# A change to a kernel

A Trainium2 kernel in Tile for eight cores. Each change is traced through the code before it is run; then its result is given, and at the end why.

## The inputs

From the reference program:

~~~python
D_MODEL = 2048
BATCH = 1
SEQ = 256
DEPTH = 1
CHUNK = 64
HEAD_DIM = 128
D_MIX = D_MODEL
W_A = 6 * HEAD_DIM
W_B = 6 * HEAD_DIM
N_POOL_GROUPS = 4
POOL_WINDOWS = (2, 4, 8, 16)
G_C = HEAD_DIM
W_C = N_POOL_GROUPS * G_C
D_IN_TOT = 3 * W_A + 2 * W_B + W_C
K_SHORT = 3
K_CONFORMER = 31
K_FFN = 3
D_FF = 5632
RMS_EPS = 1e-6
LN_EPS = 1e-5
kernel_name = "hybrid_conv_pool_streaming_trunk"
_drawn_inputs = setup_float32
def setup_float32(seed: int = 0) -> dict:
    key = jax.random.key(0)
    ks = jax.random.split(key, 20)
    f32 = jnp.float32
    nrm = lambda k, shape, scale: jax.random.normal(k, shape, f32) * scale
    gain = lambda k, shape: 1.0 + 0.05 * jax.random.normal(k, shape, f32)
    return {
        "x": jax.random.normal(ks[0], (BATCH, SEQ, D_MODEL), f32),
        "norm_mix_pre": gain(ks[1], (DEPTH, D_MODEL)),
        "norm_mix_post": gain(ks[2], (DEPTH, D_MODEL)),
        "norm_ffn_pre": gain(ks[3], (DEPTH, D_MODEL)),
        "norm_ffn_post": gain(ks[4], (DEPTH, D_MODEL)),
        "w_in": nrm(ks[5], (DEPTH, D_MODEL, D_IN_TOT), D_MODEL ** -0.5),
        "conv_a_w": nrm(ks[6], (DEPTH, K_SHORT, W_A), K_SHORT ** -0.5),
        "conv_b_w": nrm(ks[7], (DEPTH, K_CONFORMER, W_B), K_CONFORMER ** -0.5),
        "conv_b_bias": nrm(ks[8], (DEPTH, W_B), 0.01),
        "ln_b_gain": gain(ks[9], (DEPTH, W_B)),
        "ln_b_bias": nrm(ks[10], (DEPTH, W_B), 0.01),
        "pool_w": nrm(ks[11], (DEPTH, N_POOL_GROUPS, G_C, G_C), G_C ** -0.5),
        "pool_scale": 1.0 + 0.1 * jax.random.normal(ks[12], (DEPTH, W_C), f32),
        "w_out": nrm(ks[13], (DEPTH, D_MIX, D_MODEL), D_MIX ** -0.5),
        "w_up": nrm(ks[14], (DEPTH, D_MODEL, 2 * D_FF), D_MODEL ** -0.5),
        "conv_ffn_w": nrm(ks[15], (DEPTH, K_FFN, 2 * D_FF), K_FFN ** -0.5),
        "conv_ffn_bias": nrm(ks[16], (DEPTH, 2 * D_FF), 0.01),
        "w_down": nrm(ks[17], (DEPTH, D_FF, D_MODEL), D_FF ** -0.5),
    }
def setup_float32(seed=0):
    import zlib
    import numpy as np
    out = dict(_drawn_inputs(seed))
    spreads = {}
    factors = {'conv_b_bias': 6.861, 'ln_b_gain': 2.693, 'ln_b_bias': 22.232, 'conv_ffn_bias': 6.916}
    for name, (base, spread) in spreads.items():
        noise = np.random.default_rng([zlib.crc32(name.encode()), seed]).standard_normal(out[name].shape)
        drawn = base * np.exp(spread * noise) if base else spread * noise
        out[name] = __import__('jax').numpy.asarray(drawn.astype(out[name].dtype))
    for name, factor in factors.items():
        out[name] = (out[name] * factor).astype(out[name].dtype)
    return out
def setup_inputs():
    return {k: jnp.asarray(v).astype(jnp.bfloat16) for k, v in setup_float32(0).items()}
~~~

## The kernel

This version passes the check below.

~~~python
import ml_dtypes
import numpy as np
import concourse.bass as bass
from concourse import mybir
from concourse.masks import make_identity
BF = mybir.dt.bfloat16
F32 = mybir.dt.float32
ACTF = mybir.ActivationFunctionType
ALU = mybir.AluOpType
G = [list(range(8))]
ALL = ("core_a", "core_b", "hbm")
AG = "R p f -> S p R f"
def input_shard_spec():
    return {
        "w_out": (None, None, ALL),
        "w_down": (None, ALL, None),
        "norm_mix_post": (None, ALL),
        "conv_a_w": (None, None, ALL),
        "conv_b_w": (None, None, ALL),
        "conv_b_bias": (None, ALL),
        "ln_b_gain": (None, ALL),
        "ln_b_bias": (None, ALL),
    }
def tables():
    win = (2, 4, 8, 16)
    band = np.zeros((8, 128, 272), np.float32)
    tok = np.arange(256)
    for r in range(8):
        w = win[r // 2]
        d = tok[None, :] - tok[:, None]
        full = ((d >= 0) & (d < w)) / np.minimum(tok + 1, w)[None, :] - (d == 0)
        band[r, :, 0:144] = full[0:128, 0:144]
        band[r, :, 144:272] = full[128:256, 128:256]
    m = np.arange(128)[None, :]
    k = np.arange(128)[:, None]
    mask = (k // 8 == m // 8) / 2048.0
    selg = (np.arange(8)[:, None] == m % 8)
    eye = np.eye(128).astype(ml_dtypes.bfloat16)
    return eye, band.reshape(1024, 272).astype(ml_dtypes.bfloat16), mask.astype(np.float32), selg.astype(np.float32)
N_DVE_TAPS = 6
def kernel(tc, ins, outs):
    nc = tc.nc
    ET = mybir.EngineType
    with (
        tc.sbuf_pool(name="sb", bufs=1) as sb,
        tc.sbuf_pool(name="tmp", bufs=3) as tp,
        tc.psum_pool(name="ps", bufs=1) as ps,
        tc.manual_schedule(engines={ET.SP, ET.PE, ET.DVE, ET.Activation}),
    ):
        body(tc, nc, ins, outs[0], sb, tp, ps)
def body(tc, nc, ins, out, sb, tp, ps):
    eye_np, band_np, mask_np, selg_np = tables()
    eye_d = nc.inline_tensor(eye_np, name="eye_c")
    band_d = nc.inline_tensor(band_np, name="band_c")
    mask_d = nc.inline_tensor(mask_np, name="mask_tok")
    selg_d = nc.inline_tensor(selg_np, name="sel_gain")
    mm, dma, tr = nc.tensor.matmul, nc.sync.dma_start, nc.tensor.transpose
    act_, tt, ts = nc.scalar.activation, nc.vector.tensor_tensor, nc.vector.tensor_scalar
    stt, vcopy = nc.vector.scalar_tensor_tensor, nc.vector.tensor_copy
    MUL, ADD, SUB = ALU.mult, ALU.add, ALU.subtract
    TS = [slice(0, 128), slice(128, 256)]
    def bank(i, shape, dtype=F32, name="pb"):
        return ps.tile(shape, dtype, name=name, tag=f"bank{i}")
    def tile(shape, dtype, name, tag=None):
        return sb.tile(shape, dtype, name=name, tag=tag or name)
    def exchange(stream, *moves):
        with tc.collective(replica_groups=G, shared_outs=[d for d, _, _ in moves], sems=1, stream=stream) as cc:
            (recv,) = cc.sems
            n = 0
            for d, src, pat in moves:
                n += cc.remote_dma_broadcast_einops(d, src, remote_sem=recv, **pat)
            cc.wait_inc(recv, n, acquire=[d for d, _, _ in moves])
    GATHER = dict(repeat=AG)
    gate = [None]
    def after(d, first):
        tc.add_manual_dep(d.ins, first.ins.name,
                          mybir.DependencyInfo(mybir.DependencyClass.Sync, mybir.DependencyReason.DATA),
                          reason="order work that is not urgent behind work that is")
    def load(out, in_):
        d = dma(out=out, in_=in_)
        if gate[0] is not None:
            after(d, gate[0])
            gate[0] = None
        return d
    def powm(dst, v, eps=None):
        n = v.shape[-1]
        if eps is not None:
            e = tp.tile([128, 2], F32, name="pe")
            ts(e[:, 0:n], v, eps, None, ADD)
            v = e[:, 0:n]
        return nc.gpsimd.tensor_tensor(dst, v, half[:, 0:n], ALU.pow)
    x_in = ins["x"][0]
    w_in = ins["w_in"][0].rearrange("(k p) c -> p k c", p=128)
    x_sb = tile([128, 2, 2048], BF, "x_sb", "xbig")
    ident = tile([128, 128], BF, "ident")
    vrb = tile([32, 96], BF, "vrb")
    for T in range(2):
        for h in range(2):
            load(out=x_sb[:, T, 1024 * h:1024 * h + 1024], in_=x_in[TS[T], 1024 * h:1024 * h + 1024])
    pid = nc.sync.partition_id()
    pidv = nc.vector.partition_id()
    ones = tile([128, 128], BF, "ones")
    nc.vector.memset(ones[:], 1.0)
    VAL, GATE, CG, V, B, C = range(6)
    wi = [tile([128, 16, 64 if i == C else 96], BF, f"wi{i}", f"ws{i}") for i in range(6)]
    def load_in(i, off):
        for h in range(2):
            load(out=wi[i][:, 8 * h:8 * h + 8, :], in_=w_in[:, 8 * h:8 * h + 8, bass.ds(pid * 96 + off, 96)])
    base16 = tile([128, 16], BF, "base16")
    sel = tile([128, 8, 128], BF, "sel")
    vr0 = tile([16, 128], BF, "vr0")
    vr1 = tile([28, 128], BF, "vr1")
    nc.vector.memset(vr1[:], 0.0)
    nc.scalar.dma_start(out=ident[:], in_=eye_d[:, :])
    nc.scalar.dma_start(out=vr0[:], in_=ins["norm_mix_pre"][0].rearrange("(k p) -> k p", p=128))
    nc.scalar.dma_start(out=vrb[0:31, :], in_=ins["conv_b_w"][0])
    nc.gpsimd.dma_start(out=vrb[31:32, :], in_=ins["conv_b_bias"][:, :])
    w_out = ins["w_out"][0]
    woc = tile([128, 4, 256], BF, "woc")
    pw = tile([128, 4, 128], BF, "pw")
    wo = tile([128, 8, 2, 256], BF, "wo")
    band = tile([128, 272], BF, "band")
    load_in(VAL, 2304)
    load_in(GATE, 3072)
    load_in(CG, 768)
    load_in(V, 1536)
    load(out=pw[:], in_=ins["pool_w"][0].rearrange("g c d -> (g c) d").rearrange("(p j) d -> p j d", j=4))
    load(out=band[:], in_=band_d[bass.ds(pid * 128, 128), :])
    load(out=wi[C][:], in_=w_in[:, :, bass.ds(pid * 64 + 3840, 64)])
    w_up = ins["w_up"][0].rearrange("(r j p) c -> p j r c", p=128, j=2)
    wu = tile([128, 16, 2, 640], BF, "wu")
    def load_up(c0, c1, ns):
        for n in ns:
            for g in range(2):
                load(out=wu[:, n:n + 2, g, c0:c1],
                     in_=w_up[:, n // 8, n % 8:n % 8 + 2, bass.ds(pid * 704 + g * 5632 + c0, c1 - c0)])
    dum = tile([1, 1], F32, "dum")
    act_(dum[:], ones[0:1, 0:1], ACTF.Silu)
    def warm(n, b=7):
        wm = bank(b, [128, 128], name="wm")
        for _ in range(n):
            mm(wm[:], ones[:], ones[:], start=True, stop=True)
    warm(12)
    for dst, src in ((vr1[18:19, 0:96], ins["ln_b_gain"][:, :]),
                     (vr1[19:20, 0:96], ins["ln_b_bias"][:, :]),
                     (vr1[21:24, 0:96], ins["conv_a_w"][0]),
                     (vr1[0:16, :], ins["norm_ffn_pre"][0].rearrange("(k p) -> k p", p=128)),
                     (vr1[16:18, :], ins["norm_mix_post"][0].rearrange("(k p) -> k p", p=128)),
                     (vr1[24:28, :], ins["pool_scale"][0].rearrange("(k p) -> k p", p=128))):
        nc.gpsimd.dma_start(out=dst, in_=src)
    ident32 = tile([128, 128], F32, "ident32")
    vcopy(ident32[:], ident[:])
    ones32 = tile([128, 128], F32, "ones32")
    nc.vector.memset(ones32[:], 1.0)
    mean1 = tile([128, 1], BF, "mean1")
    nc.vector.memset(mean1[:], 1.0 / 2048)
    half = tile([128, 2], F32, "half")
    nc.vector.memset(half[:], -0.5)
    epsv = tile([128, 8], F32, "epsv")
    nc.vector.memset(epsv[:], 1e-6 / 8)
    eps = tile([128, 1], F32, "eps")
    nc.vector.memset(eps[:], 1e-6)
    cB = tile([96, 286], BF, "cB")
    nc.vector.memset(cB[:, 0:30], 0.0)
    cA = tile([96, 258], BF, "cA")
    nc.vector.memset(cA[:, 0:2], 0.0)
    xT = tile([128, 16, 256], BF, "xT")
    xg = tile([128, 16, 256], BF, "xg", "xgh")
    g0 = tile([128, 16], BF, "g0")
    ssx = tile([128, 2], F32, "ssx")
    r1 = tile([128, 2], F32, "r1")
    wBf = tile([96, 31], F32, "wBf")
    wB = tile([96, 31], BF, "wB")
    dB = tile([96, 31, 96], BF, "dB")
    nd = N_DVE_TAPS
    ss4 = tile([128, 2, 2], F32, "ss4")
    def build_dB(j0, j1):
        return nc.gpsimd.tensor_tensor(
            dB[:, j0:j1, :], ident[0:96, 0:96].unsqueeze(1).broadcast_to([96, j1 - j0, 96]),
            wB[:, j0:j1].unsqueeze(2).broadcast_to([96, j1 - j0, 96]), MUL)
    jx = tile([128, 1024], BF, "jx", "rc0")
    pts = []
    cbb = tile([96, 1], F32, "cbb")
    r1h = tile([128, 2], F32, "r1h")
    r1q = tile([128, 2], F32, "r1q")
    for T in range(2):
        for h in range(2):
            ks = slice(8 * h, 8 * h + 8)
            act_(jx[:], x_sb[:, T, 1024 * h:1024 * h + 1024], ACTF.Square, scale=2048 ** -0.5,
                 accum_out=ss4[:, T, h:h + 1])
            pt = bank(2 * T + h, [128, 8, 128], BF, name=f"pt{T}{h}")
            for i in range(8):
                k = 8 * h + i
                tr(pt[:, i, :], x_sb[:, T, 128 * k:128 * k + 128], ident[:])
            pts.append((ks, T, pt))
            if T == 0 and h == 0:
                pv0 = bank(6, [128, 16], BF, name="pv0")
                tr(pv0[:], vr0[:], ident[0:16, 0:16])
                vcopy(g0[:], pv0[:])
            if T == 1 and h == 0:
                pvb = bank(7, [96, 32], BF, name="pvb")
                tr(pvb[:], vrb[:], ident[0:32, 0:32])
                ts(wBf[:], pvb[:, 0:31], 0.5, None, MUL)
                vcopy(cbb[:], pvb[:, 31:32])
                vcopy(wB[:], wBf[:])
                build_dB(nd, 15)
                b2 = build_dB(15, 23)
            tt(xg[:, ks, TS[T]], pt[:], g0[:, ks].unsqueeze(2).broadcast_to([128, 8, 128]), MUL)
    nc.vector.scalar_tensor_tensor(ssx[:], ss4[:, :, 0], 1e-6, ss4[:, :, 1], ADD, ADD)
    pw_r1 = powm(r1[:], ssx[:])
    b3 = build_dB(23, 31)
    after(b2, pw_r1)
    after(b3, b2)
    ts(r1h[:], r1[:], 0.5, None, MUL)
    tt(r1q[:], r1[:], r1[:], MUL)
    def copy_x(some):
        for ks, T, pt in some:
            act_(xT[:, ks, TS[T]], pt[:], ACTF.Copy)
    copy_x(pts[:2])
    def mm_in(i, p, T, ks=range(16), first=True):
        for k in ks:
            mm(p, xg[:, k, TS[T]], wi[i][:, k, :], start=(first and k == 0), stop=(k == 15), skip_group_check=True)
    p_val = [bank(4 + T, [128, 96], name=f"p_val{T}") for T in range(2)]
    p_gate = [bank(6 + T, [128, 96], name=f"p_gate{T}") for T in range(2)]
    p_gt = [bank(T, [96, 128], BF, name=f"p_gt{T}") for T in range(2)]
    p_c = bank(4, [128, 2, 96], name="p_c")
    glu = [tile([128, 96], BF, f"glu{T}") for T in range(2)]
    vs = [tile([128, 96], F32, f"vs{T}") for T in range(2)]
    th = [tile([128, 96], F32, f"th{T}") for T in range(2)]
    H = (range(8), range(8, 16))
    warm(4, 7)
    mm_in(VAL, p_val[0][:], 0)
    mm_in(VAL, p_val[1][:], 1)
    mm_in(GATE, p_gate[0][:], 0)
    mm_in(GATE, p_gate[1][:], 1)
    for T in range(2):
        ts(vs[T][:], p_val[T][:], r1[:, T:T + 1], None, MUL)
    for T in range(2):
        act_(th[T][:], p_gate[T][:], ACTF.Tanh, scale=r1h[:, T:T + 1])
    for T in range(2):
        stt(glu[T][:], th[T][:], 1.0, vs[T][:], ADD, MUL)
        tr(p_gt[T][:], glu[T][:], ident[:])
        act_(cB[:, 30 + 128 * T:158 + 128 * T], p_gt[T][:], ACTF.Copy)
        if T == 0:
            mm_in(CG, p_c[:, 0, :], 0, H[0])
            mm_in(CG, p_c[:, 1, :], 1, H[0], False)
    pv1 = bank(5, [128, 28], BF, name="pv1")
    tr(pv1[:], vr1[:], ident[0:28, 0:28])
    copy_x(pts[2:])
    acc = tile([96, 256], F32, "acc")
    for T, j in [(0, 0)] + [(t, j + 1 - t) for j in range(nd - 1) for t in (0, 1)] + [(1, nd - 1)]:
        o = 128 * T + j
        if j == 0:
            ts(acc[:, TS[T]], cB[:, o:o + 128], wBf[:, 0:1], cbb[:], MUL, ADD)
        else:
            stt(acc[:, TS[T]], cB[:, o:o + 128], wBf[:, j:j + 1], acc[:, TS[T]], MUL, ADD)
    p_cb = [bank(6 + T, [96, 128], name=f"p_cb{T}") for T in range(2)]
    for T in range(2):
        for j in range(nd, 31):
            o = 128 * T + j
            mm(p_cb[T][:], dB[:, j, :], cB[:, o:o + 128], start=(j == nd), stop=(j == 30))
    yb = tile([96, 256], BF, "yb")
    sqb = tile([96, 256], BF, "sqb")
    p_st = bank(2, [128, 4], name="p_st")
    p_yt = [bank(T, [128, 96], BF, name=f"p_yt{T}") for T in range(2)]
    p_v = bank(5, [128, 2, 96], name="p_v")
    stb = tile([128, 4], F32, "stb")
    stb_all = tile([128, 8, 4], F32, "stb_all")
    vc = tile([128, 28], F32, "vc")
    lng, lnb = vc[0:96, 18:19], vc[0:96, 19:20]
    dA = tile([96, 3, 96], BF, "dA")
    p_pw = bank(3, [128, 4, 128], BF, name="p_pw")
    pwT = tile([128, 4, 128], BF, "pwT")
    for g in range(4):
        tr(p_pw[:, g, :], pw[:, g, :], ident[:])
    mm_in(CG, p_c[:, 0, :], 0, H[1], False)
    for T in range(2):
        tt(yb[:, TS[T]], p_cb[T][:], acc[:, TS[T]], ADD)
        act_(sqb[:, TS[T]], yb[:, TS[T]], ACTF.Square)
        if T == 0:
            vcopy(vc[:], pv1[:])
        else:
            for j in range(3):
                ts(dA[:, j, :], ident[0:96, 0:96], vc[:, 21 + j:22 + j][0:96], None, MUL)
        tr(p_yt[T][:], yb[:, TS[T]], ident[0:96, 0:96])
        mm(p_st[:, 2 * T:2 * T + 1], yb[:, TS[T]], ones[0:96, 0:1], start=(T == 0), stop=True, skip_group_check=True)
        last = mm(p_st[:, 2 * T + 1:2 * T + 2], sqb[:, TS[T]], ones[0:96, 0:1], start=False, stop=True,
                  skip_group_check=True)
        if T == 0:
            mm_in(CG, p_c[:, 1, :], 1, H[1], False)
    vcopy(stb[:], p_st[:])
    exchange("sb", (stb_all[:], stb[:], GATHER))
    load(out=woc[:], in_=w_out[1536:2048, :].rearrange("(g p) c -> p g c", p=128))
    gate[0] = last
    load(out=wi[B][:, 0:8, :], in_=w_in[:, 0:8, bass.ds(pid * 96, 96)])
    load(out=wi[B][:, 8:16, :], in_=w_in[:, 8:16, bass.ds(pid * 96, 96)])
    load(out=wo[0:96, :, 1, :], in_=w_out[768:1536, :].rearrange("(r p) c -> p r c", p=96))
    act_(pwT[:].rearrange("d g (c j) -> d j g c", j=4), p_pw[:].rearrange("d j (g c) -> d j g c", g=4), ACTF.Copy)
    cs = tile([128, 2, 96], F32, "cs")
    for T in range(2):
        act_(cs[:, T, :], p_c[:, T, :], ACTF.Copy, scale=r1q[:, T:T + 1])
    p_u = bank(7, [128, 2, 64], name="p_u")
    for T in range(2):
        mm_in(C, p_u[:, T, :], T, range(16), T == 0)
    uT = tile([128, 2, 64], BF, "uT")
    for T in range(2):
        act_(uT[:, T, :], p_u[:, T, :], ACTF.Copy, scale=r1[:, T:T + 1])
    wosc = tile([128, 4, 256], BF, "wosc")
    for g in range(4):
        ts(wosc[:, g, :], woc[:, g, :], vc[:, 24 + g:25 + g], None, MUL)
    wpo = tile([128, 4, 256], BF, "wpo")
    p_ws = []
    for i, b in ((0, 2), (1, 3)):
        p_w = bank(b, [128, 2, 256], name=f"p_w{i}")
        for g in range(2):
            mm(p_w[:, g, :], pwT[:, 2 * i + g, :], wosc[:, 2 * i + g, :], start=(g == 0), stop=True,
               skip_group_check=True)
        p_ws.append(p_w)
    act_(wpo[:, 0:2, :], p_ws[0][:], ACTF.Copy)
    st4 = tile([128, 4], F32, "st4")
    nc.vector.tensor_reduce(st4[:], stb_all[:].rearrange("p r s -> p s r"), mybir.AxisListType.X, ADD)
    ms = tile([128, 2], F32, "ms")
    ts(ms[:], st4[:, 0:4:2], 1.0 / 768, None, MUL)
    e2 = tile([128, 2], F32, "e2")
    ts(e2[:], st4[:, 1:4:2], 1.0 / 768, 1e-5, MUL, ADD)
    m2 = tile([128, 2], F32, "m2")
    tt(m2[:], ms[:], ms[:], MUL)
    var = tile([128, 2], F32, "var")
    tt(var[:], e2[:], m2[:], SUB)
    rl = tile([128, 2], F32, "rl")
    powm(rl[:], var[:])
    vcopy(wpo[:, 2:4, :], p_ws[1][:])
    gown = tile([128, 2], F32, "gown")
    vcopy(gown[:], vc[:, bass.ds(pidv * 2, 2)])
    gpg = tile([128, 2], F32, "gpg")
    tt(gpg[:], gown[:], vc[:, 16:18], MUL)
    xg2 = tile([128, 16, 256], BF, "xg2", "xbig")
    def scale_x(ns):
        for n in ns:
            k = 2 * (n % 8) + n // 8
            ts(xg2[:, n, :], xT[:, k, :], vc[:, k:k + 1], None, MUL)
    mm_in(V, p_v[:, 0, :], 0)
    yA = tile([128, 256], BF, "yA")
    yB = tile([128, 256], BF, "yB")
    p_po = bank(7, [64, 256], name="p_po")
    mm(p_po[:, 0:144], uT[:, 0, :], band[:, 0:144], start=True, stop=False, skip_group_check=True)
    mm(p_po[:, 128:256], uT[:, 1, :], band[:, 144:272], start=False, stop=True, skip_group_check=True)
    act_(yB[96:128, :], p_po[32:64, :], ACTF.Copy)
    def load_pool(j):
        for e in range(2):
            q = 64 * e + 32 * j
            load(out=wo[96:128, e:8:2, j, :], in_=wpo[q:q + 32, :, :])
    load_pool(1)
    mm_in(V, p_v[:, 1, :], 1, H[0], False)
    p_b = [bank(3 if T else 6, [128, 96], name=f"p_b{T}") for T in range(2)]
    p_bt = [bank(7 if T else 4, [96, 128], BF, name=f"p_bt{T}") for T in range(2)]
    bt = [tile([128, 96], BF, f"bt{T}") for T in range(2)]
    yns, yB_all, yA_all = [], [], []
    for T in range(2):
        yn = tp.tile([128, 96], BF, name="yn")
        ts(yn[:], p_yt[T][:], ms[:, T:T + 1], rl[:, T:T + 1], SUB, MUL)
        yns.append(yn)
    cvt = tile([128, 2, 96], BF, "cvt")
    p_yn = [bank(T, [96, 128], BF, name=f"p_yn{T}") for T in range(2)]
    for T in range(2):
        tr(p_yn[T][:], yns[T][:], ident[:])
        if T == 0:
            mm_in(V, p_v[:, 1, :], 1, H[1], False)
            tt(cvt[:], p_v[:], cs[:], MUL)
    for T in range(2):
        mm_in(B, p_b[T][:], T, H[0])
    p_cv = bank(4, [96, 256], BF, name="p_cv")
    for T in range(2):
        tr(p_cv[:, TS[T]], cvt[:, T, :], ident[:])
    for T in range(2):
        silu = act_(yB[0:96, TS[T]], p_yn[T][:], ACTF.Silu, scale=lng, bias=lnb)
        yB_all.append(tile([128, 8, 128], BF, f"yB_all{T}", f"ryB{T}"))
        exchange(f"yb{T}", (yB_all[T][:], yB[:, TS[T]], GATHER))
    gate[0] = silu
    load(out=wo[0:96, :, 0, :], in_=w_out[0:768, :].rearrange("(r p) c -> p r c", p=96))
    load_pool(0)
    act_(cA[:, 2:258], p_cv[:], ACTF.Copy)
    act_(yA[96:128, :], p_po[0:32, :], ACTF.Copy)
    scale_x(range(0, 7))
    for T in range(2):
        mm_in(B, p_b[T][:], T, H[1], False)
        act_(bt[T][:], p_b[T][:], ACTF.Copy, scale=r1[:, T:T + 1])
        if T == 1:
            cvs = tile([96, 256], F32, "cvs")
            p_ca = bank(5, [96, 256], name="p_ca")
            for j in range(3):
                mm(p_ca[:], dA[:, j, :], cA[:, j:j + 256], start=(j == 0), stop=(j == 2))
            tr(p_bt[0][:], bt[0][:], ident[:])
    warm(4, 0)
    act_(cvs[:], p_ca[:], ACTF.Copy)
    tr(p_bt[1][:], bt[1][:], ident[:])
    act_(dum[:], bt[1][0:1, 0:1], ACTF.Sqrt, scale=0.0, bias=eps[0:1, :])
    for T in range(2):
        last = tt(yA[0:96, TS[T]], p_bt[T][:], cvs[:, TS[T]], MUL)
        ya = tile([128, 8, 128], BF, f"yA_all{T}", f"ryA{T}")
        exchange(f"ya{T}", (ya[:], yA[:, TS[T]], GATHER))
        yA_all.append(ya)
    scale_x(range(7, 16))
    cf = tile([4, 2, 704], BF, "cf")
    cfw = ins["conv_ffn_w"][0].rearrange("j (g c) -> j g c", g=2)
    cfb = ins["conv_ffn_bias"].rearrange("j (g c) -> j g c", g=2)
    load(out=cf[0:3, :, :], in_=cfw[:, :, bass.ds(pid * 704, 704)])
    load(out=cf[3:4, :, :], in_=cfb[:, :, bass.ds(pid * 704, 704)])
    selg32 = tile([8, 128], F32, "selg32")
    load(out=selg32[:], in_=selg_d[:, :])
    grow = tile([8, 256], BF, "grow")
    load(out=grow[:], in_=ins["norm_ffn_post"][0].rearrange("(u f) -> u f", f=256))
    gate[0] = last
    load_up(0, 256, range(0, 6, 2))
    xTo = tile([128, 2, 256], BF, "xTo")
    act = tile([128, 6, 256], BF, "act", "dB")
    wd = [tile([128, 2048], BF, f"wd{k}", f"ws{k}") for k in range(6)]
    p_z = [bank(2 + T, [128, 2, 128], name=f"p_z{T}") for T in range(2)]
    def mm_out(half_, T, j, rs):
        yall = yB_all if half_ else yA_all
        for r in rs:
            mm(p_z[T][:, j, :], wo[:, r, half_, 128 * j:128 * j + 128], yall[T][:, r, :],
               start=(half_ == 1 and r == 0 and j == 0), stop=(half_ == 0 and r == 7), skip_group_check=True)
    warm(4, 0)
    for half_, T, j in ((1, 0, 0), (1, 0, 1), (1, 1, 0), (1, 1, 1), (0, 0, 0), (0, 0, 1)):
        mm_out(half_, T, j, range(8))
    gz = tile([128, 2, 2, 128], BF, "gz")
    zsend = tile([128, 2, 2, 128], BF, "zsend")
    sqz = tile([128, 2, 2, 128], BF, "sqz")
    z_all, sz_all = [], []
    rz = tile([128, 2], F32, "rz")
    rzb = [tile([128, 128], BF, f"rzb{T}") for T in range(2)]
    dzs = []
    between = []
    def row_scale(T, meanwhile=None):
        st = tile([128, 1], F32, f"szs{T}")
        jk8 = tp.tile([128, 8], F32, name="jk8")
        stt(jk8[:], sz_all[T][:].rearrange("p r s -> p (r s)"), 1.0, epsv[:], MUL, ADD, accum_out=st[:])
        sv = tile([128, 1], F32, f"sv{T}")
        act_(sv[:], st[:], ACTF.Sqrt)
        if meanwhile:
            between.append(meanwhile())
        nc.vector.reciprocal(rz[:, T:T + 1], sv[:])
    def row_diag(T):
        dz = tp.tile([128, 128], BF, name="dz")
        ts(dz[:], ident[:], rz[:, T:T + 1], None, MUL)
        dzs.append(dz)
    def row_bcast(T):
        p_r = bank(6 + T, [128, 128], name=f"p_r{T}")
        mm(p_r[:], ones[:], dzs[T][:], start=True, stop=True)
        vcopy(rzb[T][:], p_r[:])
    for T in range(2):
        z_all.append([tile([128, 8, 128], BF, f"z_all{T}{j}") for j in range(2)])
        sz_all.append(tile([128, 8, 1], F32, f"stz_all{T}"))
        act_(sqz[:, T], p_z[T][:], ACTF.Square)
        if T == 0:
            mm_out(0, 1, 0, range(7))
        else:
            row_diag(0)
            warm(8, 1)
            for j in range(2):
                last = act_(zsend[:, T, j, :], p_z[T][:, j, :], ACTF.Copy, scale=gpg[:, j:j + 1])
        p_s = bank(5, [128, 1], name=f"p_s{T}")
        stz = tile([128, 1], F32, f"stz{T}")
        for j in range(2):
            mm(p_s[:], sqz[:, T, j, :], mean1[:], start=(j == 0), stop=(j == 1))
        vcopy(stz[:], p_s[:])
        if T:
            row_bcast(0)
        if T == 0:
            ts(zsend[:, T, 0, :], p_z[T][:, 0, :], gpg[:, 0:1], None, MUL)
            gate[0] = act_(zsend[:, T, 1, :], p_z[T][:, 1, :], ACTF.Copy, scale=gpg[:, 1:2])
            load_up(0, 256, range(6, 8, 2))
            mm_out(0, 1, 0, range(7, 8))
            mm_out(0, 1, 1, range(8))
        sm = (sz_all[T][:], stz[:], GATHER)
        zm = [(z_all[T][j][:], zsend[:, T, j, :], GATHER) for j in range(2)]
        if T == 0:
            exchange("sz0", sm)
            for j in range(2):
                exchange(f"z0{j}", zm[j])
            vcopy(xTo[:], xT[:, bass.ds(pidv * 2, 2), :])
            selg = tile([8, 128], BF, "selg")
            vcopy(selg[:], selg32[:])
            with nc.allow_low_precision("zeros and ones"):
                nc.vector.tensor_reduce(base16[:], ident[:].rearrange("p (r a) -> p a r", a=16),
                                        mybir.AxisListType.X, ADD)
            row_scale(0)
        else:
            exchange("sz1", sm)
            exchange("z1", *zm)
            for t in (act[64:128, 5, :], wd[5][64:128, :], sel[:]):
                after(nc.gpsimd.memset(t, 0.0), last)
    gate[0] = last
    load_up(0, 256, range(8, 16, 2))
    load_up(256, 640, range(0, 16, 2))
    wuc = tile([128, 16, 128], BF, "wuc", "xT")
    for j in range(2):
        for g in range(2):
            load(out=wuc[:, 8 * j:8 * j + 8, 64 * g:64 * g + 64],
                 in_=w_up[:, j, :, bass.ds(pid * 704 + g * 5632 + 640, 64)])
    xo = tile([128, 2, 256], BF, "xo", "pw")
    xf = x_in.rearrange("t (u f) -> (t u) f", f=256)
    for T in range(2):
        load(out=xo[:, T, :], in_=xf[bass.ds(pid * 128 + T * 1024, 128), :])
    mask = tile([128, 128], F32, "mask")
    load(out=mask[:], in_=mask_d[:, :])
    w_dn = ins["w_down"][0]
    for k in range(6):
        kp = 128 if k < 5 else 64
        load(out=wd[k][0:kp, :], in_=w_dn[128 * k:128 * k + kp, :])
    sq2 = tile([128, 2, 2, 2, 128], BF, "sq2", "woc")
    for T in range(2):
        for j in range(2):
            act_(gz[:, T, j, :], p_z[T][:, j, :], ACTF.Copy, scale=vc[:, 16 + j:17 + j])
        act_(sq2[:, T, 0], gz[:, T], ACTF.Square)
    p_s2 = bank(5, [128, 4], name="p_s2")
    st2 = tile([128, 4], F32, "st2")
    st2_all = tile([128, 8, 4], F32, "st2_all")
    h = tile([128, 16, 256], BF, "h", "xgh")
    p_up = {i: bank(i, [128, 2, 256], name=f"p_up{i}") for i in range(2)}
    def up_mm(i, n, t0, t1, first):
        rhs = h[:, n, t0:t1]
        if i < 5:
            for g in range(2):
                mm(p_up[i][:, g, t0:t1], wu[:, n, g, 128 * i:128 * i + 128], rhs,
                   start=(first and g == 0), stop=(n == 15), skip_group_check=True)
        else:
            mm(p_up[i][:, 0, t0:t1], wuc[:, n, :], rhs, start=first, stop=(n == 15), skip_group_check=True)
    def make_hz(T, n0, n1):
        hz = tp.tile([128, 4, 128], BF, name="hz")
        j = n0 // 8
        tt(hz[:, 0:n1 - n0, :], z_all[T][j][:, n0 - 8 * j:n1 - 8 * j, :],
           rzb[T][:].unsqueeze(1).broadcast_to([128, n1 - n0, 128]), MUL)
        return T, n0, n1, hz
    def add_x(T, n0, n1, hz):
        tt(h[:, n0:n1, TS[T]], hz[:, 0:n1 - n0, :], xg2[:, n0:n1, TS[T]], ADD)
    def make_h(*blocks):
        for b in [make_hz(*b) for b in blocks]:
            add_x(*b)
    def up_block(T, ns):
        for n in ns:
            for i in range(2):
                up_mm(i, n, 128 * T, 128 * T + 128, T == 0 and n == 0)
    warm(12, 1)
    make_h((0, 0, 2), (0, 2, 4))
    up_block(0, range(0, 4))
    make_h((0, 4, 8))
    up_block(0, range(4, 6))
    row_scale(1, lambda: make_hz(0, 8, 12))
    act_(dum[:], ones[0:1, 0:1], ACTF.Silu)
    row_diag(1)
    add_x(*between[0])
    row_bcast(1)
    up_block(0, range(6, 8))
    p_cw = bank(4, [128, 11, 4], BF, name="p_cw")
    for i in range(5):
        for g in range(2):
            tr(p_cw[:, 2 * i + g, :], cf[:, g, 128 * i:128 * i + 128], ident[0:4, 0:4])
    for g in range(2):
        tr(p_cw[64 * g:64 * g + 64, 10, :], cf[:, g, 640:704], ident[0:4, 0:4])
    cw = tile([128, 11, 4], F32, "cw")
    act_(cw[:], p_cw[:], ACTF.Copy)
    p_g = bank(2, [128, 256], name="p_g")
    mm(p_g[:], selg[:], grow[:], start=True, stop=True)
    gpost = tile([128, 256], F32, "gpost")
    act_(gpost[:], p_g[:], ACTF.Copy)
    warm(2, 3)
    up_block(0, range(8, 10))
    make_h((1, 0, 4))
    for T in range(2):
        tt(sq2[:, T, 1], gz[:, T], xTo[:, :, TS[T]], MUL)
    up_block(1, range(0, 4))
    for T in range(2):
        for q in range(2):
            for j in range(2):
                mm(p_s2[:, 2 * q + T:2 * q + T + 1], sq2[:, T, q, j, :], mean1[:],
                   start=(T == 0 and q == 0 and j == 0), stop=(j == 1), skip_group_check=True)
    make_h((1, 4, 8))
    sent = vcopy(st2[:], p_s2[:])
    exchange("s2", (st2_all[:], st2[:], GATHER))
    up_block(0, range(10, 12))
    up_block(1, range(4, 8))
    make_h((0, 12, 16), (1, 8, 12))
    make_h((1, 12, 16))
    up_block(0, range(12, 16))
    up_block(1, range(8, 16))
    for u in range(8):
        after(nc.gpsimd.tensor_copy(sel[:, u, u::8], base16[:]), sent)
    x2 = tile([128, 2, 256], F32, "x2", "wosc")
    zos, zts = [], []
    for T in range(2):
        gzr = tp.tile([128, 2, 128], BF, name="gzr")
        tt(gzr[:], gz[:, T], rzb[T][:].unsqueeze(1).broadcast_to([128, 2, 128]), MUL)
        p_zt = bank(7 - T, [128, 256], BF, name=f"p_zt{T}")
        for j in range(2):
            tr(p_zt[:, 128 * j:128 * j + 128], gzr[:, j, :], ident[:])
        zt = tile([128, 256], BF, f"zt{T}")
        act_(zt[:], p_zt[:], ACTF.Copy)
        zts.append(zt)
        zos.append(tile([128, 256], BF, f"zo{T}"))
    exchange("zo", *[(zos[T][:], zts[T][:], dict(rearrange="R (S a) f -> S (a R) f")) for T in range(2)])
    t4 = tile([128, 4], F32, "t4")
    nc.vector.tensor_reduce(t4[:], st2_all[:].rearrange("p r s -> p s r"), mybir.AxisListType.X, ADD)
    q1 = tile([128, 2], F32, "q1")
    tt(q1[:], t4[:, 0:2], rz[:], MUL)
    stt(q1[:], t4[:, 2:4], 2.0, q1[:], MUL, ADD)
    tt(q1[:], q1[:], rz[:], MUL)
    tt(q1[:], q1[:], ssx[:], ADD)
    rx = tile([128, 2], F32, "rx")
    powm(rx[:], q1[:])
    dx = tile([128, 2, 128], BF, "dx")
    for T in range(2):
        ts(dx[:, T, :], ident[:], rx[:, T:T + 1], None, MUL)
    def gate_a(i):
        u = []
        p = p_up[i]
        for g in range(2 if i < 5 else 1):
            ci = 2 * i + g
            us = tp.tile([128, 256], BF, name=f"us{g}")
            c = tp.tile([128, 256], F32, name=f"cv{g}")
            tt(us[:], p[:, g, :], rxb[:], MUL)
            act_(c[:], us[:], ACTF.Identity, scale=cw[:, ci, 2:3], bias=cw[:, ci, 3:4])
            u.append((us, c, ci))
        return u
    def gate_b(i, u):
        for d in (1, 2):
            for us, c, ci in u:
                stt(c[:, d:256], us[:, 0:256 - d], cw[:, ci, 2 - d:3 - d], c[:, d:256], MUL, ADD)
        kp = 128 if i < 5 else 64
        sg = tp.tile([128, 256], BF, name="sg")
        act_(sg[0:kp, :], u[0][1][0:kp, :], ACTF.Silu)
        return sg
    def gate_c(i, u, sg):
        if i < 5:
            nc.gpsimd.tensor_tensor(act[:, i, :], sg[:], u[1][1][:], MUL)
        else:
            tt(act[0:64, 5, :], sg[0:64, :], u[0][1][64:128, :], MUL)
    for i in range(2, 6):
        p_up[i] = bank(i, [128, 2, 256], name=f"p_up{i}")
        for n in range(16):
            up_mm(i, n, 0, 256, n == 0)
            if i == 2 and n == 5:
                p_x = bank(6, [128, 256], name="p_x")
                mm(p_x[:], ones[:], dx[:].rearrange("p t f -> p (t f)"), start=True, stop=True)
                rxb = tile([128, 256], F32, "rxb")
                act_(rxb[:], p_x[:], ACTF.Copy)
    pend = None
    for i in range(6):
        u = gate_a(i)
        if pend is not None:
            gate_c(*pend)
        pend = (i, u, gate_b(i, u))
    for T in range(2):
        tt(x2[:, T, :], zos[T][:], xo[:, T, :], ADD)
    gate_c(*pend)
    act_(dum[:], act[0:1, 5, 255:256], ACTF.Sqrt, scale=0.0, bias=eps[0:1, :])
    banks = [[6, 7, 0, 1], [2, 3, 4, 5]]
    oa = tile([128, 2, 8, 256], BF, "oa", "xgh")
    recvs = []
    pds = {}
    def down(T, c, ks):
        for k in ks:
            mm(pds[T, c][:], act[:, k, TS[T]], wd[k][:, 512 * c:512 * c + 512], start=(k == 0), stop=(k == 5))
    lastz = [None]
    def evac(T, u, src, eng=None):
        zs = tile([128, 256], BF, f"zs{T}{u}", f"zs{u}")
        lastz[0] = act_(zs[:], src, ACTF.Copy) if u % 2 == 0 or T == 1 and u not in (3, 5) else vcopy(zs[:], src)
        return u, zs
    def send(T, c):
        return [evac(T, 2 * c + v, pds[T, c][:, 256 * v:256 * v + 256]) for v in range(2)]
    pzs, sss, fos = {}, {}, {}
    def sum_up(T):
        if T == 0:
            pz = tile([128, 256], F32, "pz0")
            nc.vector.tensor_reduce(pz[:], recvs[T][:].rearrange("p r f -> p f r"), mybir.AxisListType.X, ADD)
        else:
            pz = bank(6, [128, 256], name=f"pz{T}")
            for u in range(8):
                mm(pz[:], sel[:, u, :], recvs[1][u // 7][:, u % 7, :], start=(u == 0), stop=(u == 7))
        ss = tile([128, 1], F32, f"ss{T}")
        jk = tile([128, 256], BF, f"jk{T}")
        act_(jk[:], pz[:], ACTF.Square, accum_out=ss[:])
        fo = tile([128, 256], F32, f"fo{T}")
        tt(fo[:], pz[:], gpost[:], MUL)
        sss[T], fos[T] = ss, fo
    def normed(T):
        pq = bank(0, [128, 1], name=f"pq{T}")
        mm(pq[:], mask[:], sss[T][:], start=True, stop=True)
        rv = tile([128, 1], F32, f"rv{T}")
        act_(rv[:], pq[:], ACTF.Sqrt, bias=eps[:])
        ro = tile([128, 1], F32, f"ro{T}")
        nc.vector.reciprocal(ro[:], rv[:])
        og = tile([128, 256], BF, f"og{T}")
        stt(og[:], fos[T][:], ro[:], x2[:, T, :], MUL, ADD)
        return og
    def store(T, p0, p1):
        return nc.sync.dma_start(
            out=out[0][128 * T:128 * T + 128, :].rearrange("(r a) (u f) -> (a u) r f", r=8, f=256)[p0:p1],
            in_=oa[p0:p1, T])
    def send_all(T, zz, cc, recv):
        n = 0
        for u, zs in zz:
            if T == 0:
                dst, pat = recvs[0][u::8, :, :], "R (S a) f -> S a R f"
            else:
                dst, pat = recvs[1][u // 7][:, u % 7, :], "R (S a) f -> S (R a) f"
            n += cc.remote_dma_broadcast_einops(dst, zs[:], remote_sem=recv, rearrange=pat)
        return n
    for T in range(2):
        recvs.append(tile([128, 8, 256], BF, "recv0", "rc0") if T == 0 else
                     [tile([128, 7, 256], BF, "recv1a", "rc1"), tile([128, 1, 256], BF, "recv1b")])
        for c in range(4):
            pds[T, c] = bank(banks[T][c], [128, 512], name=f"p_dn{T}{c}")
        if T == 0:
            for c in range(4):
                down(0, c, range(4))
            with tc.collective(replica_groups=G, shared_outs=[recvs[0][:]], sems=1, stream="dn0") as cc:
                (recv,) = cc.sems
                tot = 0
                for c in range(4):
                    down(0, c, (4, 5))
                    tot += send_all(0, send(0, c), cc, recv)
                cc.wait_inc(recv, tot, acquire=[recvs[0][:]])
    down(1, 0, range(6))
    early = send(1, 0)
    sum_up(0)
    down(1, 1, range(6))
    early += send(1, 1)
    with tc.collective(replica_groups=G, shared_outs=[t[:] for t in recvs[1]], sems=2, stream="dn1") as cc:
        recv, recvb = cc.sems
        tot = send_all(1, early, cc, recv)
        down(1, 2, range(6))
        tot += send_all(1, send(1, 2), cc, recv)
        for v, p in ((0, pds[1, 3]), (1, bank(7, [128, 512], name="p_dn14"))):
            for k in range(6):
                o = 1536 + 256 * v
                mm(p[:, 0:256], act[:, k, TS[1]], wd[k][:, o:o + 256], start=(k == 0), stop=(k == 5))
            zz = [evac(1, 6 + v, p[:, 0:256], nc.scalar)]
            if v == 0:
                og = normed(0)
                tot += send_all(1, zz, cc, recv)
            else:
                totb = send_all(1, zz, cc, recvb)
        cc.wait_inc(recv, tot, acquire=[recvs[1][0][:]])
        cc.wait_inc(recvb, totb, acquire=[recvs[1][1][:]])
    for q in range(2):
        exchange(f"oa0{q}", (oa[64 * q:64 * q + 64, 0], og[64 * q:64 * q + 64, :], GATHER))
    warm(6, 1)
    for q in range(2):
        store(0, 64 * q, 64 * q + 64)
    sum_up(1)
    og = normed(1)
    for q in range(4):
        exchange(f"oa1{q}", (oa[32 * q:32 * q + 32, 1], og[32 * q:32 * q + 32, :], GATHER))
    for q in range(4):
        store(1, 32 * q, 32 * q + 32)
~~~

## The check

Each version is built for the chip and then run in the instruction-level simulator with its race detector on. The run must end, and the outputs must be finite and agree with the reference within bounds. A version can fail by a data race, a semaphore race, a deadlock, NaN or inf, wrong values, a read of memory that it has not written, or a refusal by the build. The simulator fills memory that was never written with NaN and refuses most reads of bytes that still belong to an earlier tile. Tile gives a tile its slot at its first write; tiles of one tag take their slots in the order in which the code first writes them, while other ready work may be reordered; a deadlock over slots is found when the kernel is built.

## Change 1, to the kernel above

~~~diff
--- before.py
+++ after.py
@@ -1,5 +1,6 @@
 import ml_dtypes
 import numpy as np
+from concourse.libnrt import ArmIdentity, get_dma_mask_from_physical
 import concourse.bass as bass
 from concourse import mybir
 from concourse.masks import make_identity
@@ -48,12 +49,20 @@
         tc.manual_schedule(engines={ET.SP, ET.PE, ET.DVE, ET.Activation}),
     ):
         body(tc, nc, ins, outs[0], sb, tp, ps)
+def chip_ranks(arm):
+    first = int(arm) // 8 * 8
+    by_rank = {}
+    for k in range(first, first + 8):
+        a = ArmIdentity(k, n=512)
+        by_rank[a.logical % 8] = a
+    return [by_rank[r] for r in range(8)]
 def body(tc, nc, ins, out, sb, tp, ps):
     eye_np, band_np, mask_np, selg_np = tables()
     eye_d = nc.inline_tensor(eye_np, name="eye_c")
     band_d = nc.inline_tensor(band_np, name="band_c")
     mask_d = nc.inline_tensor(mask_np, name="mask_tok")
     selg_d = nc.inline_tensor(selg_np, name="sel_gain")
+    ET = mybir.EngineType
     mm, dma, tr = nc.tensor.matmul, nc.sync.dma_start, nc.tensor.transpose
     act_, tt, ts = nc.scalar.activation, nc.vector.tensor_tensor, nc.vector.tensor_scalar
     stt, vcopy = nc.vector.scalar_tensor_tensor, nc.vector.tensor_copy
@@ -744,14 +753,23 @@
                 totb = send_all(1, zz, cc, recvb)
         cc.wait_inc(recv, tot, acquire=[recvs[1][0][:]])
         cc.wait_inc(recvb, totb, acquire=[recvs[1][1][:]])
-    for q in range(2):
-        exchange(f"oa0{q}", (oa[64 * q:64 * q + 64, 0], og[64 * q:64 * q + 64, :], GATHER))
+    def gather(T, og):
+        with tc.collective(replica_groups=G, shared_outs=[oa[:, T]], sems=1, stream=f"oa{T}") as cc:
+            (recv,) = cc.sems
+            for arm in tc.SwitchCoreId([ET.Pool], n=512):
+                ranks = chip_ranks(arm)
+                masks = [get_dma_mask_from_physical(int(a) % 128, int(ranks[0]) % 128) for a in ranks]
+                me = arm.logical % 8
+                cc.remote_dma(oa[:, T, me, :], og[:], remote_sem=recv, pid=ranks[0].pa.pnc,
+                              routing_id=ranks[0].pa.rid, dma_engine_mask=masks[me])
+                if me == 0:
+                    cc.wait_inc(recv, sum(bin(m).count("1") for m in masks), acquire=[oa[:, T]])
+    gather(0, og)
     warm(6, 1)
     for q in range(2):
         store(0, 64 * q, 64 * q + 64)
     sum_up(1)
     og = normed(1)
-    for q in range(4):
-        exchange(f"oa1{q}", (oa[32 * q:32 * q + 32, 1], og[32 * q:32 * q + 32, :], GATHER))
+    gather(1, og)
     for q in range(4):
         store(1, 32 * q, 32 * q + 32)
~~~

### Trace

1. The diff, hunk by hunk.
   - Hunk 1 imports `ArmIdentity` and `get_dma_mask_from_physical`. No memory is touched.
   - Hunk 2 adds `chip_ranks(arm)`, a list of eight arms of one chip ordered by `logical % 8`, and defines `ET` in `body`.
   - Hunk 3a removes the two `oa0{q}` broadcasts (64 partitions each) and adds `gather(T, og)`: one collective per T, one semaphore `recv`, stream `oa{T}`, destination `oa[:, T, me, :]`, source `og[:]`, target `ranks[0]`, and a wait only under `if me == 0`.
   - Hunk 3b removes the four `oa1{q}` broadcasts (32 partitions each) and calls `gather(1, og)`. All six `store` calls stay.

2. Names and helper. `ET` inside `body` is bound before `gather` uses `ET.Pool`. `chip_ranks`: for arm 0, `first` is 0 and k runs 0 to 7. For arm 13, `first` is 8 and k runs 8 to 15. For arm 511, `first` is 504. Each group gives eight entries if `a.logical % 8` is a permutation of 0..7 within the chip; a collision would raise a KeyError while building. The definition of `ArmIdentity` is not printed, so no fault is taken from it.

3. Shapes of the moved data. `og` is `[128, 256]` BF. `oa` is `[128, 2, 8, 256]`, so `oa[:, T, me, :]` is `[128, 256]`, and at `me` = 0, 3, 7 it covers byte offsets 0, 1536, 3584 inside T's 4096-byte half. The former pattern `R p f -> S p R f` put rank R's block in the same place, `oa[p, T, R, f]`. On rank 0 the eight blocks fill the whole half. Layout question for rank 0: closed by this equality.

4. Is the count right on rank 0? `masks[r]` is the engine mask for rank r sending to rank 0, and sender `me` passes `dma_engine_mask=masks[me]`. Rank 0 waits for the sum of set bits over the eight masks, its own included. Each sender executes one `remote_dma`. If each engine in the mask posts one increment, the sum equals what arrives. The Trainium skill's DMA page says that each participating engine's last descriptor increments the semaphore, which agrees with the form of this count; the remote builder's own lines are left out. All arrivals are needed to meet the full sum, so there is no early pass.

5. Does rank 0 order its store behind the arrivals? `cc.wait_inc(recv, ..., acquire=[oa[:, T]])` is on Pool inside the arm, and the acquire names the half that `store(T, ...)` reads with `in_=oa[p0:p1, T]`. T=0 and T=1 have separate streams and semaphores and separate 4 KiB halves. Rank 0's stores are therefore behind complete data.

6. Does a sender overwrite rank 0's slot early? `oa` has tag `xgh`, the slot of `xg` and then `h`. `h` is last read by `up_mm`. The collective still lists `shared_outs=[oa[:, T]]`, as the removed `exchange` did for its slices. Furthermore a sender reaches `gather(0, og)` only after `normed(0)`, which needs `sum_up(0)` and thus `act` slices from every core's up phase, rank 0's included, and `act` is computed after rank 0's matmuls on `h`. That closes the overwrite on rank 0.

7. `og` for T=0 and T=1 are distinct tiles, named `og0` and `og1` with `bufs=1`, and neither name is reused later. Senders' reads of `og` therefore meet no later write.

8. Now the other ranks: who writes `oa` on rank 3? Before the change every rank's `exchange` broadcast to all eight, so each core's `oa[.., T]` received eight blocks and its own `cc.wait_inc` acquired them. After the change, tracing rank 3 at T=0: `me` is 3, it sends `og` with `pid=ranks[0].pa.pnc` and `routing_id=ranks[0].pa.rid`, that is to rank 0. The `if me == 0` test is false, so no wait and no acquire are executed. No rank targets rank 3. Rank 7 is the same. The only destination used by any arm is rank 0.

9. What reads `oa` on rank 3? After `gather(0, og)`, `store(0, 0, 64)` and `store(0, 64, 128)` are plain Python outside `SwitchCoreId`, on `nc.sync.dma_start`. They are not conditioned on `me`. So every core reads its own `oa[0:64, 0]` and `oa[64:128, 0]`, 4096 bytes per partition, and later four times `oa[32q:32q+32, 1]`.

10. Could some other line fill those bytes under the name `oa`? Searching the code: `oa` is named in its `tile(...)` line, in `store`, and in the gather. No memset, copy or load writes it. On ranks 1 to 7 the slot `xgh` holds 8192 bytes per partition last written by `add_x` as `h` (`[128, 16, 256]` BF, also 8192 bytes). The stores therefore read bytes that are still `h`'s, with no write of `oa` on that core.

11. What does this read lead to? The simulator refuses most reads of bytes that still belong to an earlier tile. On ranks 1 to 7 the first store of T=0 is such a read. If it were let through, ranks 1 to 7 would put normalised-branch inputs from `h`, finite, in `out`, which are wrong values there. Which ranks' `out` the check compares is not printed; the refused read does not depend on that, provided ownership follows each core's executed writes.

12. Remaining places. A count left unmet on ranks 1 to 7 cannot hang, as nothing waits there on `recv`. The `dn0` and `dn1` collectives are unchanged. The removed blocks took with them seven ranks' receive waits, which is the same fault as step 9. No new tile is added, so space is unchanged.

13. Weighing: rank 0's path closes by its full-count wait and acquire. On ranks 1 to 7 the unconditional `store(0, 0, 64)` reads an `oa` that nobody wrote there, on every schedule. The forecast is a refused read of another tile's bytes; the next possibility is finite wrong values on those ranks, and a pass remains possible only if those cores' reads and outputs are not looked at.

Verdict before the run: it reads memory that it has not written, or goes out of bounds (chance of passing: 22 in 100).

### Result

The version read memory that it had not written, or went out of bounds.

~~~text
concourse.bass_interp.WorkerFailure: Worker process crashed during simulation: 2 (exit code 1), 3 (exit code 1), 4 (exit code 1), 5 (exit code 1), 6 (exit code 1), 7 (exit code 1), 8 (exit code 1)
Worker 2 raised RuntimeError: Attempt to read data for sbuf tensor oa_1416 (id: 178) accessed memory that's potentially conflicting with
- h_945 (line 74, id: 122)
(The other workers' errors are in this exception's `raised`, and on stderr.)
~~~

## Why change 1 failed

Another version passed the same check. Against the failing version:

~~~diff
--- before.py
+++ after.py
@@ -665,7 +665,7 @@
     gate_c(*pend)
     act_(dum[:], act[0:1, 5, 255:256], ACTF.Sqrt, scale=0.0, bias=eps[0:1, :])
     banks = [[6, 7, 0, 1], [2, 3, 4, 5]]
-    oa = tile([128, 2, 8, 256], BF, "oa", "xgh")
+    oa = h[:].rearrange("p (t r) f -> p t r f", t=2)
     recvs = []
     pds = {}
     def down(T, c, ks):
~~~

The deciding rule is in the section on the check, and the message shows it applied: the simulator refuses most reads of bytes that still belong to an earlier tile. Every arm calls `cc.remote_dma(oa[:, T, me, :], og[:], ...)` with `pid=ranks[0].pa.pnc`, so all eight blocks land on rank 0. The `store` calls stand after the switch and run on every core. On the other seven nothing writes `oa`, whose tag `xgh` still holds `h`, last written by `add_x`. Both are 8192 bytes per partition. The first refused read is likely `store(0, 0, 64)`. Workers 2 to 8 crash; worker 1 is absent, likely rank 0. Only worker 2's text is printed.

In the original, each `exchange` on `oa` used `GATHER`, which pushed every block to every core.

The repair's `oa = h[:].rearrange("p (t r) f -> p t r f", t=2)` makes the same bytes part of `h`. This silences the check: seven cores still store leftover `h` values. That the version passes shows the check does not reject those outputs; likely only rank 0's is compared. On a chip (not run) both versions would store the same leftovers there, while rank 0 gets its eight blocks. The code thus points to a checker objection only, if rank 0's output alone counts.

The trace in hindsight. Steps 8 to 10 decided it: all sends target `ranks[0]`, while `store` is unconditional.

Step 5, "is on Pool inside the arm", is false: `cc.wait_inc` by default executes nothing and only declares the count, for which later accesses to the acquired buffer wait.

Step 12, "nothing waits there on `recv`", is false: a dependent after the join waits for the largest total over the arms, and the join pads the other arms up to it. Its conclusion of no hang stands: the passing version has the same counts and ran to its end. Step 8's "no wait and no acquire are executed" has the same fault, since the stores after the join wait on those ranks too. Step 12 is also wrong to call lost receive waits the same fault as step 9: what the seven ranks lost is the writes to `oa`.

Step 4 rested on the left-out remote builder, and step 2 on the left-out `ArmIdentity`. The passing version settles step 11's doubt as far as the check goes: leftover values on those ranks do not fail it. Byte counts and offsets recount correctly.

To carry over. When an all-to-all broadcast becomes a gather to one core, check on each other core who writes the destination tile before any unconditional read of it. A view of the earlier tile can quiet the refusal without supplying the data.
